# A change to a kernel

A Trainium2 kernel in raw Bass. Each change is traced through the code before it is run; then its result is given, and at the end why.

## The inputs

From the reference program:

~~~python
D_MODEL = 2048
BATCH = 1
SEQ = 256
DEPTH = 1
DEC_BATCH = 8
DEC_SEQ = 1
PAST_LEN = 2048
PAGE_SIZE = 128
N_MEM = 256
CHUNK = 128
GMLP_GROUPS = 6
GMLP_GROUP_DIM = 128
GMLP_WIDTH = GMLP_GROUPS * GMLP_GROUP_DIM
POOL_WINDOWS = (2, 4, 8, 16)
POOL_GROUPS = len(POOL_WINDOWS)
POOL_GROUP_DIM = 192
POOL_WIDTH = POOL_GROUPS * POOL_GROUP_DIM
POOL_STATE = max(POOL_WINDOWS) - 1
XA_HEADS = 4
XA_HEAD_DIM = 128
XA_WIDTH = XA_HEADS * XA_HEAD_DIM
N_BRANCHES = 3
IN_WIDTH = 2 * GMLP_WIDTH + POOL_WIDTH + XA_WIDTH + N_BRANCHES * D_MODEL
SPLITS = (GMLP_WIDTH, 2 * GMLP_WIDTH, 2 * GMLP_WIDTH + POOL_WIDTH,
          2 * GMLP_WIDTH + POOL_WIDTH + XA_WIDTH)
N_EXPERT_GROUPS = 4
EXPERTS_PER_GROUP = 8
N_EXPERTS = N_EXPERT_GROUPS * EXPERTS_PER_GROUP
TOP_K = 2
D_EXPERT = 512
EPS = 1e-6
kernel_name = "hybrid_gmlp_pool_memxattn_hmoe_step"
_drawn_inputs = setup_inputs
def setup_inputs(seed: int = 0) -> dict:
    key = jax.random.key(seed)
    ks = iter(jax.random.split(key, 48))
    f32 = jnp.float32
    def nrm(shape, scale):
        return jax.random.normal(next(ks), shape, f32) * scale
    def gain(shape):
        return 1.0 + 0.05 * jax.random.normal(next(ks), shape, f32)
    G, E = N_EXPERT_GROUPS, EXPERTS_PER_GROUP
    return {
        "x_prompt": nrm((BATCH, SEQ, D_MODEL), 1.0),
        "x_sample": nrm((DEC_BATCH, DEC_SEQ, D_MODEL), 1.0),
        "mem_prompt": nrm((BATCH, N_MEM, D_MODEL), 1.0),
        "cache_mem_k": nrm((DEPTH, DEC_BATCH, N_MEM, XA_HEADS, XA_HEAD_DIM), 1.0),
        "cache_mem_v": nrm((DEPTH, DEC_BATCH, N_MEM, XA_HEADS, XA_HEAD_DIM), 1.0),
        "state_pool": nrm((DEPTH, DEC_BATCH, POOL_STATE, POOL_WIDTH), 1.0),
        "g_mix": gain((DEPTH, D_MODEL)),
        "w_in": nrm((DEPTH, D_MODEL, IN_WIDTH), D_MODEL ** -0.5),
        "ln_v_g": gain((DEPTH, GMLP_WIDTH)),
        "ln_v_b": nrm((DEPTH, GMLP_WIDTH), 0.02),
        "w_s": nrm((DEPTH, GMLP_GROUPS, CHUNK, CHUNK), CHUNK ** -0.5),
        "b_s": gain((DEPTH, GMLP_GROUPS, CHUNK)),
        "w_pool": nrm((DEPTH, POOL_GROUPS, POOL_GROUP_DIM, POOL_GROUP_DIM), POOL_GROUP_DIM ** -0.5),
        "pool_scale": gain((DEPTH, POOL_WIDTH)),
        "g_mem": gain((DEPTH, D_MODEL)),
        "w_mkv": nrm((DEPTH, D_MODEL, 2 * XA_WIDTH), D_MODEL ** -0.5),
        "w_br_a": nrm((DEPTH, GMLP_WIDTH, D_MODEL), GMLP_WIDTH ** -0.5),
        "w_br_b": nrm((DEPTH, POOL_WIDTH, D_MODEL), POOL_WIDTH ** -0.5),
        "w_br_c": nrm((DEPTH, XA_WIDTH, D_MODEL), XA_WIDTH ** -0.5),
        "w_o": nrm((DEPTH, D_MODEL, D_MODEL), D_MODEL ** -0.5),
        "g_ffn": gain((DEPTH, D_MODEL)),
        "w_rg": nrm((DEPTH, D_MODEL, G), D_MODEL ** -0.5),
        "b_rg": nrm((DEPTH, G), 0.01),
        "w_re": nrm((DEPTH, G, D_MODEL, E), D_MODEL ** -0.5),
        "b_re": nrm((DEPTH, G, E), 0.01),
        "w_gate": nrm((DEPTH, G, E, D_MODEL, D_EXPERT), D_MODEL ** -0.5),
        "w_up": nrm((DEPTH, G, E, D_MODEL, D_EXPERT), D_MODEL ** -0.5),
        "w_down": nrm((DEPTH, G, E, D_EXPERT, D_MODEL), D_EXPERT ** -0.5),
        "g_final": gain((D_MODEL,)),
    }
def setup_inputs(seed=0):
    import zlib
    import numpy as np
    out = dict(_drawn_inputs(seed))
    spreads = {}
    factors = {'ln_v_b': 2.935, 'b_re': 8.39}
    for name, (base, spread) in spreads.items():
        noise = np.random.default_rng([zlib.crc32(name.encode()), seed]).standard_normal(out[name].shape)
        drawn = base * np.exp(spread * noise) if base else spread * noise
        out[name] = __import__('jax').numpy.asarray(drawn.astype(out[name].dtype))
    for name, factor in factors.items():
        out[name] = (out[name] * factor).astype(out[name].dtype)
    return out
~~~

## The kernel

This version passes the check below. Parts that the changes do not touch are left out, as marked.

~~~python
import concourse.bass as bass
from concourse import mybir
from contextlib import ExitStack
F32 = mybir.dt.float32
F32R = mybir.dt.float32r
BF16 = mybir.dt.bfloat16
I32 = mybir.dt.int32
ALU = mybir.AluOpType
ACT = mybir.ActivationFunctionType
AX = mybir.AxisListType
P = 128
D = 2048
KT = D // P
TP, TS = 256, 8
T = TP + TS
TILES = ((0, P), (P, P), (TP, TS))
# ... lines 17 to 28 left out
SCALE = float(DH) ** -0.5
CAP = 32
EPR = 4
ROUNDS = NX // EPR
CHUNK = 4096
CC = CHUNK // KT
FAR = 16384
N_MKV, N_Z, N_GRP = 8, 22, 8
N_OUT = N_Z + 8 * N_GRP
N_UNIT = N_MKV + N_OUT + KT
PIECES = 2
Z_COLS = (768, 1024, 1280, 2304, 2560, 1536, 1792, 2048, 0, 256, 512)
GATE_COL = 2816
Z_V, Z_Q, Z_P, Z_U, Z_G = 8, 14, 18, 24, 30
Z_O = Z_G + 6 * N_GRP
Z_END = Z_O + 16
EARLY = (2, 3, 1, 9, 4)
CPR = 24
CREDIT = 8
# ... lines 48 to 56 left out
JOINT, QUARTER = 4, 4
K_JOINT = KT - JOINT
_n = 0
def _span(count):
    global _n
    _n += count
    return _n - count
# ... lines 64 to 76 left out
A_SO = _span(1)
A_HO[2] = _span(1)
A_OT = _span(1)
# ... lines 80 to 100 stand in the diff
    (x_prompt, x_sample, x_cols, mem_prompt, mem_cols, k_cols, cache_v, state_cols, gain_cols, dense_units, ln_v_g, ln_v_b,
     w_s_cols, b_s, pool_blocks, router_cols, b_rg, b_re, expert_chunks, g_final) = io
    (y_prompt, y_sample, new_k, new_v, new_st_p, new_st_s, new_gv) = outs
    ctx = ExitStack()
    with ctx:
        def sb(name, n, dt=F32):
            return ctx.enter_context(nc.sbuf_tensor(name, [P, n], dt))
        def sem(name):
            return ctx.enter_context(nc.semaphore(name))
        arena = -(-nc.sbuf_base // 32) * 32
        ring = sb("ring", 4 * CHUNK + P)
        x_all = sb("x_all", 3 * D)
        trunk = sb("trunk", 3 * KT * T)
        side = sb("side", 17424 + CHUNK)
        ident = sb("ident", P)
        small = sb("small", 304)
        npass_i = sb("npass_i", 1, I32)
        bank = [ctx.enter_context(nc.psum_tensor(f"bank{i}", [P, 512], F32)) for i in range(8)]
        def view(t, at, *dims):
            n = 1
            for d in dims:
                n *= d
            v = t[:, at:at + n]
            if len(dims) == 1:
                return v
# ... lines 126 to 132 stand in the diff
        x_rows = view(trunk, 0, 2, D)
        mem_rows = view(trunk, 2 * KT * T, 2, D)
        mem_squares = view(trunk, KT * T + 2 * BW, D)
        stA = view(trunk, 2 * KT * T, 6, 272)
        stB = view(trunk, 2 * KT * T + 1632, 6, 272)
        u_tmp = view(trunk, 2 * KT * T + 3264, 3, T)
# ... lines 139 to 152 stand in the diff
        Pp = [[view(side, at + b * 512 + t * NM, NM) for t in range(2)] for b in range(2)]
# ... lines 154 to 238 left out
        lg = view(side, at, 3, 36)
# ... lines 240 to 269 left out
        wr = view(side, at, KT, 36)
        lgb = view(side, at + 576, 36)
# ... lines 272 to 274 left out
        spread_g = view(side, at, P)
        at += P
        assert at <= 17424 + CHUNK, at
        acc2 = view(trunk, 2 * CHUNK, 2, D)
# ... lines 279 to 296 stand in the diff
        mx = view(small, 272, NH, 2)
        negm = view(small, 280, NH, 2)
# ... lines 299 to 312 left out
        state_in, router_in, gfin_in = sem("state_in"), sem("router_in"), sem("gfin_in")
        cache_in = [sem(f"cache{i}_in") for i in range(6)]
        kv_out, gv_out, st_out, y_out = sem("kv_out"), sem("gv_out"), sem("st_out"), sem("y_out")
        z_ready, z_done = sem("z_ready"), sem("z_done")
        aux_ready, aux_done = sem("aux_ready"), sem("aux_done")
        br_ready, merged = sem("br_ready"), sem("merged")
# ... lines 319 to 323 left out
        ck_used, cv_used = sem("ck_used"), sem("cv_used")
# ... lines 325 to 340 stand in the diff
        e_used, p_ready, p_step, silu_done, h_ready, y_ready = (
            sem("e_used"), sem("p_ready"), sem("p_step"), sem("silu_done"), sem("h_ready"), sem("y_ready"))
        sq_done, f_var, f_sqrt, f_rms = sem("sq_done"), sem("f_var"), sem("f_sqrt"), sem("f_rms")
        cidx_step, half_full, acc2_in, spread_ok = sem("cidx_step"), sem("half_full"), sem("acc2_in"), sem("spread_ok")
# ... lines 345 to 366 left out
        def _(sp):
# ... lines 368 to 393 left out
            for n in range(5 - N_MKV, N_Z + 2):
# ... lines 395 to 435 left out
                if n == 15:
                    values_load(2)
                    values_load(3)
                    sp.wait_ge(aux_ready, A_SS + 1)
# ... lines 440 to 445 left out
            with sp.Fori(0, N_GRP - 1) as g:
                for u in range(2, 10):
                    sp.wait_ge(*lo_after(N_Z + u - 2, g))
# ... lines 449 to 456 stand in the diff
                sp.dma_start(words(c, n0, n1, first).rearrange("p (o n) -> p o n", o=1), src).then_inc(signal, 16)
            def one_load(c, round_of, first=False):
# ... lines 459 to 476 left out
            for n in range(N_OUT - 6, N_OUT + 16):
                next_unit(N_MKV + n)
                if n == N_OUT - 6:
                    sp.wait_ge(aux_done, A_PL + 6)
                    sp.dma_start(wr, router_cols).then_inc(router_in, 16)
# ... lines 482 to 506 stand in the diff
            half_load(10, 0, half0_full)
            sp.wait_ge(*lo_after(N_OUT + 14))
# ... lines 509 to 512 left out
            sp.wait_ge(*lo_after(N_OUT + 15))
# ... lines 514 to 517 left out
# ... lines 518 to 525 stand in the diff
# ... lines 526 to 534 left out
            for c in range(11, 11 + HALVED):
                sp.wait_ge(half_used, c - 10)
# ... lines 537 to 542 stand in the diff
# ... lines 543 to 573 left out
            for i in range(4):
                t, cols = i // 2, slice(i % 2 * 1024, (i % 2 + 1) * 1024)
# ... lines 576 to 578 left out
# ... lines 579 to 585 stand in the diff
            nc.gpsimd.memset(ident[:, :], 0.0).then_inc(pool_chain, 1)
            pool.wait_ge(pool_chain, 1)
            nc.gpsimd.affine_select(out=ident[:, :], in_=ident[:, :], compare_op=ALU.not_equal, fill=1.0, base=0,
                                    pattern=[[-1, P]], channel_multiplier=1).then_inc(id_ok, 1)
# ... lines 590 to 596 stand in the diff
# ... lines 597 to 600 left out
# ... lines 601 to 613 stand in the diff
# ... lines 614 to 662 left out
        def _(act):
            act.dma_start(gains, gain_cols).then_inc(gcol_in, 16)
            chain = [0]
            def link(ins):
                chain[0] += 1
                ins.then_inc(act_chain, 1)
                act.wait_ge(act_chain, chain[0])
# ... lines 670 to 719 left out
            nc.scalar.activation(rx, ssx, ACT.Sqrt, scale=1.0 / D, bias=eps_col).then_inc(x_sqrt, 1)
# ... lines 721 to 727 left out
# ... lines 728 to 739 stand in the diff
                    act.wait_ge(aux_done, A_VR + 2)
                ps = bank[2 + (A_SC[hd] + TURN) % AUX]
                for t in range(2):
                    ins = nc.scalar.activation(Pp[hd % 2][t],
                                               ps[:, t * NM:(t + 1) * NM], ACT.Exp, bias=negm[:, hd, t:t + 1],
                                               scale=SCALE, accum_out=rs[:, hd, t:t + 1])
# ... lines 746 to 812 left out
            def branch_high(i):
                j0, j1 = BR_PARTS[i]
                nc.scalar.activation(br_hi[:, j0:j1, :], brT[:, j0:j1, :], ACT.Copy).then_inc(br_hi_done, 1)
# ... lines 816 to 823 left out
            with act.Fori(1, N_GRP) as g:
# ... lines 825 to 859 stand in the diff
                with act.Fori(0, ROUNDS) as r:
                    it = k * ROUNDS + r
                    act.wait_ge(e_used, it * CPR + (CREDIT + 8))
                    nc.scalar.activation(hs, bank[0][:, :], ACT.Silu, scale=slot_rms).then_inc(silu_done, 1)
                    for n in range(4):
# ... lines 865 to 867 left out
                        nc.scalar.activation(y[:, n % 2, :], bank[2 + n][:, :], ACT.Copy).then_inc(y_ready, 1)
                        if n == 0:
                            nc.scalar.activation(ssf[:, 2:3], eps_col, ACT.Sqrt)
                        for t, (p0, p1, _, _) in enumerate(ACC):
                            if n == 3:
                                break
# ... lines 874 to 880 stand in the diff
                act.wait_ge(fin_ready, t + 1)
                nc.scalar.activation(y[p0:p1, 0, :], bank[2 + t][p0:p1, :], ACT.Square, scale=D ** -0.5,
                                     accum_out=ssf[p0:p1, t:t + 1]).then_inc(fin_sq, 1)
                act.wait_ge(fin_sq, t + 1)
                nc.scalar.activation(rx[p0:p1, t:t + 1], ssf[p0:p1, t:t + 1], ACT.Sqrt,
                                     bias=ss_most[p0:p1, t:t + 1]).then_inc(f_sqrt, 1)
            act.wait_ge(f_rms, 2)
            nc.scalar.activation(acc2[:, 1, 1024:1536], acc2[:, 1, 1024:1536], ACT.Copy, scale=rx[:, 1:2]).then_inc(ya_final, 1)
# ... lines 889 to 891 left out
        def _(dve):
            chain = [0]
            def link(ins):
                chain[0] += 1
                ins.then_inc(dve_chain, 1)
                dve.wait_ge(dve_chain, chain[0])
            def take(job):
                dve.wait_ge(aux_ready, job + 1)
                return bank[2 + (job + TURN) % AUX]
# ... lines 901 to 1160 left out
            with dve.Fori(1, N_GRP) as g:
                for u in range(2, 8):
# ... lines 1163 to 1207 stand in the diff
                return a.unsqueeze(2).to_broadcast([P, 3, n])
# ... lines 1209 to 1236 left out
            link(V.tensor_tensor(oh2, t8, oh1, ALU.subtract))
# ... lines 1238 to 1247 stand in the diff
                dve.wait_ge(p_step, count)
# ... lines 1249 to 1253 left out
            for jj, (b, signal, count) in enumerate(((7, first_turned, 1), (5, aux_ready, A_E + 1))):
# ... lines 1255 to 1261 stand in the diff
            link(V.tensor_scalar(thr2, thr, npf[:, 0:1], None, ALU.is_lt))
            link(V.tensor_reduce(npf[:, 1:2], thr2, AX.X, ALU.add))
            V.tensor_copy(npass_i[:, :], npf[:, 1:2]).then_inc(np_ready, 1)
            def take_gather(q, base, job):
                dve.wait_ge(aux_ready, base + (A_E + job + 1))
# ... lines 1267 to 1273 left out
            with dve.Fori(0, npass) as k:
                with dve.Fori(0, ROUNDS) as r:
                    it = k * ROUNDS + r
                    def add(n, job):
# ... lines 1278 to 1284 stand in the diff
                                        ALU.mult).then_inc(even_taken, 1)
                        dve.wait_ge(aux_ready, it * JPR + (A_E + q + 1))
# ... lines 1287 to 1290 left out
                    dve.wait_ge(acc_ready, 2)
# ... lines 1292 to 1298 stand in the diff
                    slot_hot(pos[:, :, bass.ds(r * EPR + EPR, EPR)], it + 2)
                    dve.wait_ge(comb_ok, 1)
                    slot_weights(bass.ds(r * EPR + EPR, EPR))
                    for q in range(3):
                        dve.wait_ge(g_ready, it * 4 + (q + 1))
                        V.tensor_copy(g_sb[:, q * 512:(q + 1) * 512], bank[6 + q % 2][:, :]).then_inc(g_taken, 1)
# ... lines 1305 to 1315 left out
                V.tensor_scalar(cidx, cidx, float(CAP), None, ALU.add).then_inc(cidx_step, 1)
                dve.wait_ge(cidx_step, k + 1)
            dve.wait_ge(sq_done, npass * (9 * ROUNDS) + 1)
# ... lines 1319 to 1328 stand in the diff
                V.reciprocal(rx[p0:p1, t:t + 1], rx[p0:p1, t:t + 1]).then_inc(f_rms, 1)
                dve.wait_ge(f_rms, t + 1)
            def scale(t, c0, c1):
# ... lines 1332 to 1339 stand in the diff
            scale_last(0).then_inc(y_final, 1)
            root(1)
            scale(1, 0, 1024).then_inc(y_final, 1)
# ... lines 1343 to 1346 left out
        def _(pe):
            mm, tr = nc.tensor.matmul, nc.tensor.transpose
            def aux(job):
                if job >= AUX:
                    pe.wait_ge(aux_done, job - AUX + 1)
                return bank[2 + (job + TURN) % AUX]
            def z(n):
                if n >= 2:
                    pe.wait_ge(z_done, n - 1)
                return bank[n % 2]
# ... lines 1357 to 1531 left out
            with pe.Fori(1, N_GRP) as g:
                for u in range(6):
# ... lines 1534 to 1561 stand in the diff
            for u in range(JOINT):
# ... lines 1563 to 1578 stand in the diff
                    if u == JOINT - 1:
                        ins.then_inc(z_ready, 1)
# ... lines 1581 to 1639 stand in the diff
                    n = TILES[t][1]
                    ins = mm(bank[b][:, 2 * P:2 * P + 1], P01f[0:n, t, :], rh[0:n, t:t + 1], start=t == 0, stop=t == 2)
                return ins
            pe.wait_ge(p_step, 1)
# ... lines 1644 to 1654 stand in the diff
                    return bank[7 - q % 2]
                def scatter_late():
                    pe.wait_ge(y_ready, it * 4 + 1)
# ... lines 1658 to 1674 stand in the diff
                        if t == 0:
# ... lines 1676 to 1681 stand in the diff
# ... lines 1682 to 1684 left out
                        ins.then_inc(aux_ready, 1)
# ... lines 1686 to 1704 left out
                    if c == 19:
# ... lines 1706 to 1711 stand in the diff
# ... lines 1712 to 1792 left out
        rows = mkv[4 * m * P:4 * (m + 1) * P, 512:1024]
        out[NH + m] = rows.reshape(4, P, 512).transpose(1, 0, 2).reshape(P, KT, P)
    for n in range(N_Z):
        c0 = Z_COLS[n // 2] + n % 2 * P
# ... lines 1797 to 1804 left out
    last = wo[:, K_JOINT * P:].reshape(JOINT, QUARTER, P, JOINT, P)
# ... lines 1806 to 1821 left out
    blocks = [full[kb * P:(kb + 1) * P, k * P:(k + 1) * P] for k, ks in enumerate(POOL_IN) for kb in ks]
    return np.ascontiguousarray(np.stack(blocks, axis=1))
def constant_columns(inputs):
    import numpy as np
    cols = [np.asarray(inputs[g]).reshape(KT, P).T for g in ("g_mix", "g_mem", "g_ffn")]
    cols.append(np.asarray(inputs["pool_scale"]).reshape(GG, P).T)
    cols.append(np.broadcast_to(np.asarray(inputs["w_s"])[0, :, 0, 0], (P, GG)))
    return np.concatenate(cols, axis=1)
# ... lines 1830 to 1838 left out
    arrays, ins, outs = {}, [], []
# ... lines 1840 to 1862 left out
~~~

## The check

Each version is built for the chip and then run in the instruction-level simulator with its race detector on. The run must end, and the outputs must be finite and agree with the reference within bounds. A version can fail by a data race, a semaphore race, a deadlock, NaN or inf, wrong values, a read of memory that it has not written, or a refusal by the build. The simulator fills memory that was never written with NaN and refuses most reads of bytes that still belong to an earlier tile.

## Change 1, to the kernel above

~~~diff
--- before.py
+++ after.py
@@ -80,21 +80,19 @@
 A_HO[3] = _span(1)
 A_MX = _span(5)
 A_PL = _span(6)
-A_O = _span(KT - 1)
-A_LT = _span(1)
-A_LAST = _span(1)
-A_POS = _span(1)
 A_E = _n
 AUX, TURN = 5, 4
 JPR = 22
 BR_PARTS = ((12, 16), (0, 6), (6, 12))
 JOB_LATE, JOB_PW, JOB_H, JOB_NEXT, JOB_S = 8, 11, 12, 13, (14, 17, 20)
-S0, G0 = 96, 32
+S0, G0 = 96, 65
 KS = 65
 HALVED = 3
 ACC = ((0, P, 0, P), (0, P, P, P), (S0, S0 + TS, TP - S0, S0 + TS))
-HRING = 4
+SLOT = 3 * P
 LG = 36
+TURNS = 12
+TURNED_AHEAD = 9
 POOL_IN = ((0, 1), (0, 1, 2), (1, 2), (3, 4), (3, 4, 5), (4, 5))
 N_PB = sum(len(ks) for ks in POOL_IN)
 def branch_kernel(nc, io, outs):
@@ -126,7 +124,6 @@
             names = "abc"[:len(dims)]
             pat = f"p ({' '.join(names)}) -> p {' '.join(names)}"
             return v.rearrange(pat, **dict(zip(names, dims)))
-        x = view(x_all, 0, 3, D)
         brT = view(trunk, KT * T, KT, T)
         memT = view(trunk, 2 * KT * T, KT, NM)
         xT = view(x_all, 0, KT, T)
@@ -139,14 +136,12 @@
         ln_sq = view(trunk, 2 * KT * T, BW)
         at = 0
         xs_rows, squares = view(side, 0, D), view(side, D, D)
+        hcol = view(x_all, 0, KT, SLOT)
+        xr = x_all.rearrange("p (j t c) -> p t j c", j=KT, t=3)
+        sq, sq_sum, sq_last = view(side, 0, 2, SLOT), view(side, 2 * SLOT, SLOT), view(side, 3 * SLOT, SLOT)
         vN = view(side, 0, 3, BW)
         vT = view(side, 3 * BW, GG, T)
         diff = view(side, 3 * BW, GG, T)
-        hcol = view(side, 0, HRING, T)
-        h_squares = view(side, 4 * T, T)
-        lgT = view(side, 5 * T, T)
-        fold = view(side, 6 * T, LG)
-        sq_rows = view(side, 6 * T + LG, 3, P)
         at = 4096
         kvV = view(side, at + 1024, 2, 512)
         diag = view(side, at + 1024, 5, P)
@@ -279,18 +274,18 @@
         xgT = view(side, 0, KT, P)
         P01 = trunk[:, CHUNK + 3 * D + KT * P:].rearrange("p (t e c) -> p t e c", t=3, e=EPR)
         P01f = view(trunk, CHUNK + 3 * D + KT * P, 3, P)
-        g_row = x_all[G0:G0 + 1, 2 * D:3 * D]
+        g_row = xr[G0:G0 + 1, 2, :, :]
         g_sb = view(side, 2 * P, 1536)
-        hrow = x_all.rearrange("p (t j c) -> p t j c", t=3, j=KT)
         def acc(t, c0, c1):
-            return acc2[:, t, c0:c1] if t < 2 else x[S0:S0 + TS, 2, c0:c1]
+            return acc2[:, t, c0:c1] if t < 2 else xr[S0:S0 + TS, 2, c0 // P:c1 // P, :]
+        def like(t, v):
+            return v if t < 2 else v.rearrange("p (j c) -> p j c", c=P)
         gains, gmixc, gmemc, gffnr = view(small, 0, 60), view(small, 0, KT), view(small, 16, KT), view(small, 32, KT)
         pscale = view(small, 48, GG)
         w00 = view(small, 54, GG)
         ss_all, r_all = view(small, 60, 5), view(small, 68, 5)
         one_d, ss_part, slot_rms = view(small, 230, 1), view(small, 231, 3), view(small, 234, 1)
         ssm, ssx, ssh = view(small, 60, 2), view(small, 62, 3), view(small, 65, 3)
-        ssk = view(small, 136, 3, KT)
         eps_col, ssf, ss_most = view(small, 244, 1), view(small, 245, 3), view(small, 248, 3)
         ssh4 = view(small, 259, 3, 4)
         rm, rx, rh = view(small, 68, 2), view(small, 70, 3), view(small, 73, 3)
@@ -325,16 +320,16 @@
         diff_ready, pad_ok = sem("diff_ready"), sem("pad_ok")
         s_ready, dg_ready = sem("s_ready"), sem("dg_ready")
         merge_step = sem("merge_step")
-        sq_blk, h_var, h_sqrt, hsq_ready, rows_last, wr_ok, lt_ok, lgt_ready, hsq_done = (
-            sem("sq_blk"), sem("h_var"), sem("h_sqrt"), sem("hsq_ready"), sem("rows_last"), sem("wr_ok"),
-            sem("lt_ok"), sem("lgt_ready"), sem("hsq_done"))
+        sq_blk, sq_added, h_sqrt, sq_ready, wr_ok, sq_zero, ss_ready = (
+            sem("sq_blk"), sem("sq_added"), sem("h_sqrt"), sem("sq_ready"), sem("wr_ok"), sem("sq_zero"), sem("ss_ready"))
+        turned, rows_in, pos_ready = sem("turned"), sem("rows_in"), sem("pos_ready")
         lg_ready, ht_ready, ht_done = sem("lg_ready"), sem("ht_ready"), sem("ht_done")
         joint_used, comb_ok, den_ready, den_inverse = sem("joint_used"), sem("comb_ok"), sem("den_ready"), sem("den_inverse")
         pads_ok, qp_ready, u_used, ext_ready = sem("pads_ok"), sem("qp_ready"), sem("u_used"), sem("ext_ready")
         wsT_ok, zero_ok = sem("wsT_ok"), sem("zero_ok")
         raw_full = [sem("raw0_full"), sem("raw1_full")]
         hi_done, lo_done, br_split, br_hi_done = sem("hi_done"), sem("lo_done"), sem("br_split"), sem("br_hi_done")
-        sp_step, xcol_in = sem("sp_step"), [sem("xcol0_in"), sem("xcol1_in")]
+        sp_step, xcol_in = sem("sp_step"), sem("xcol_in")
         lg_exp_in, lg_exp = sem("lg_exp_in"), sem("lg_exp")
         acc_ready, x_zero = sem("acc_ready"), sem("x_zero")
         tri_ok, sel_ready, np_ready = sem("tri_ok"), sem("sel_ready"), sem("np_ready")
@@ -449,8 +444,6 @@
                     if u == 6:
                         sp.sem_inc(sp_step, 1)
                     unit_load(sp, bass.ds(g * 8 + (N_MKV + N_Z + u), 1), u % 2)
-            def residual(k):
-                sp.dma_start(hcol[:, k % HRING:k % HRING + 2, :], x_cols[:, k:k + 2, :]).then_inc(xcol_in[k // 2 % 2], 16)
             def words_of(c, n0, n1, round_of, signal, first=False):
                 at = place(c)[1]
                 src = chunk_v[:, c, round_of, n0:n1] if c // 2 == PAIRS - 1 else pair_v[:, c // 2, round_of, at + n0:at + n1]
@@ -482,25 +475,15 @@
                     sp.dma_start(lgb[:, 0:NG], row(b_rg[0], P)).then_inc(router_in, 16)
                     sp.dma_start(lgb[:, NG:36], row(b_re[0].rearrange("g e -> (g e)"), P)).then_inc(router_in, 16)
                     first_load(0)
-                if n == N_OUT - 4:
-                    residual(0)
-                    residual(2)
+                if N_OUT - 6 < n < N_OUT - 1:
+                    js = slice((n - N_OUT + 5) * 4, (n - N_OUT + 6) * 4)
+                    sp.dma_start(hcol[:, js, 0:T], x_cols[:, js, :]).then_inc(xcol_in, 16)
                 if n >= N_OUT:
                     k = n - N_OUT
                     if k == 3:
                         sp.wait_ge(merged, 2 + 2 * N_GRP)
-                    if k >= 6 and k % 2 == 0:
-                        sp.wait_ge(aux_ready, A_O + k - 4)
-                        sp.wait_ge(lg_ready, k // 2 - 2)
-                        residual(k - 2)
-                    if k == 2:
-                        sp.wait_ge(x_zero, 1)
-                        sp.dma_start(g_row, g_final.rearrange("(o n) -> o n", o=1)).then_inc(gfin_in, 16)
                     if 3 <= k < 3 + 2 * len(EARLY) and k % 2:
                         first_load(EARLY[k // 2 - 1])
-            sp.wait_ge(aux_ready, A_O + KT - 4)
-            sp.wait_ge(lg_ready, KT // 2 - 2)
-            residual(KT - 2)
             def half_load(c, half, signal):
                 words_of(c, half * (CHUNK // 2), (half + 1) * (CHUNK // 2), slice(0, 1), signal, True)
             sp.wait_ge(joint_used, 1)
@@ -518,8 +501,10 @@
             sp.wait_ge(z_ready, Z_END)
             half_load(STAGED, 1, full[PAIR_SLOT[STAGED // 2]])
             first_load(8)
-            sp.wait_ge(rows_last, 1)
-            sp.dma_start(x[S0:S0 + TS, 2, :], x[0:TS, 2, :]).then_inc(acc2_in, 16)
+            def sample_rows():
+                sp.wait_ge(rows_in, TURNS)
+                sp.dma_start(xr[S0:S0 + TS, 2, :, :], xr[0:TS, 2, :, :]).then_inc(acc2_in, 16)
+                sp.dma_start(g_row, g_final.rearrange("(o j c) -> o j c", o=1, c=P)).then_inc(gfin_in, 16)
             def pair_after(q, p, base, of_round):
                 if p is not None:
                     sp.wait_ge(e_used, base + (p + 1))
@@ -537,6 +522,8 @@
                 half_load(c, 0, late_half)
                 sp.wait_ge(e_used, CREDIT + (c - 10))
                 half_load(c, 1, second_in[c // 2] if c % 2 else full[PAIR_SLOT[c // 2]])
+                if c == 11:
+                    sample_rows()
             for c in range(11 + HALVED, 21):
                 first_after(c, c - 11 if c < 17 else c - 10)
             for c in (21, 22, 23):
@@ -579,7 +566,7 @@
                 sp.dma_start(y_prompt[0, t * P:(t + 1) * P, cols], acc2[:, t, cols]).then_inc(y_out, 16)
             sp.wait_ge(y_final, 5)
             sp.wait_ge(ya_final, 2)
-            sp.dma_start(y_sample[:, 0, :], acc(2, 0, D)).then_inc(y_out, 16)
+            sp.dma_start(y_sample[:, 0, :].rearrange("b (j c) -> b j c", c=P), acc(2, 0, D)).then_inc(y_out, 16)
             sp.wait_ge(y_out, 80)
         @block.gpsimd
         def _(pool):
@@ -590,7 +577,7 @@
             nc.gpsimd.memset(ones_0, 1.0).then_inc(ones_ok, 1)
             nc.gpsimd.memset(spread_g, 0.0).then_inc(spread_ok, 1)
             pool.wait_ge(spread_ok, 1)
-            nc.gpsimd.memset(spread_g[G0:G0 + 1, :], 1.0).then_inc(spread_ok, 1)
+            nc.gpsimd.memset(spread_g[64:96, :], 1.0).then_inc(spread_ok, 1)
             pool.wait_ge(spread_ok, 2)
             pool.wait_ge(z_ready, N_MKV)
             nc.gpsimd.memset(ppad_flat, 0.0).then_inc(zero_ok, 1)
@@ -601,13 +588,12 @@
             nc.gpsimd.affine_select(out=wsT, in_=wsT, compare_op=ALU.is_ge, fill=0.0, base=0,
                                     pattern=[[0, GG], [1, P]], channel_multiplier=-1).then_inc(wsT_ok, 1)
             pool.wait_ge(aux_ready, A_SO + 1)
-            nc.gpsimd.memset(x[:, 2, :], 0.0).then_inc(x_zero, 1)
+            nc.gpsimd.memset(hcol[:, :, T:SLOT], 0.0).then_inc(x_zero, 1)
             pool.wait_ge(router_in, 48)
+            nc.gpsimd.memset(side[:, 0:4 * SLOT], 0.0).then_inc(sq_zero, 1)
             nc.gpsimd.tensor_tensor(wr, wr, gffnr.unsqueeze(2).to_broadcast([P, KT, 36]), ALU.mult).then_inc(wr_ok, 1)
             pool.wait_ge(br_ready, 2 * N_GRP)
             pool.wait_ge(merged, 2 + 2 * N_GRP)
-            nc.gpsimd.memset(lgT, 0.0).then_inc(lt_ok, 1)
-            nc.gpsimd.tensor_tensor(fold, ident[:, 0:LG], ident[:, 64:64 + LG], ALU.add).then_inc(lt_ok, 1)
             nc.gpsimd.memset(comb, 0.0).then_inc(tri_ok, 1)
             nc.gpsimd.memset(sel4, 0.0).then_inc(tri_ok, 1)
             nc.gpsimd.iota(cut2, pattern=[[1, NE]], base=2 - (NE - 1), channel_multiplier=0,
@@ -728,12 +714,12 @@
             xn_high(3)
             take_kv(6)
             take_kv(7)
-            def row_squares(k):
-                act.wait_ge(aux_ready, A_O + k + 1)
-                ps = bank[2 + (A_O + k + TURN) % AUX]
-                for t, (_, n) in enumerate(TILES):
-                    nc.scalar.activation(sq_rows[0:n, t, :], ps[0:n, t * P:(t + 1) * P], ACT.Square, scale=D ** -0.5,
-                                         accum_out=ssk[0:n, t, k:k + 1]).then_inc(sq_blk, 1)
+            def column_squares(k):
+                act.wait_ge(z_done, Z_O + k + 1)
+                if k > 2:
+                    act.wait_ge(sq_added, k - 2)
+                out = sq[:, k % 2, 0:T] if k else sq_sum[:, 0:T]
+                nc.scalar.activation(out, hcol[:, k, 0:T], ACT.Square).then_inc(sq_blk, 1)
             def exp_head(hd):
                 act.wait_ge(negm_ready, hd + 1 + (hd > 1))
                 if hd == 0:
@@ -825,35 +811,26 @@
                 for u in range(8):
                     gate_unit(g, u)
             nc.scalar.activation(rm, rm, ACT.Sqrt)
+            act.wait_ge(sq_zero, 1)
             for k in range(K_JOINT):
                 split_hi(k % 2, raw_count(N_OUT + k + 2), (z_ready, Z_O + k + 1))
-                row_squares(k)
+                column_squares(k)
             for u in range(JOINT - 2):
                 split_hi(u % 2, raw_count(N_OUT + K_JOINT + u + 2), (joint_used, u + 1))
             for k in range(K_JOINT, KT - 1):
-                act.wait_ge(sq_blk, 3 * k)
-                row_squares(k)
-            act.wait_ge(lg_ready, KT // 2)
-            act.wait_ge(lt_ok, 1)
-            nc.scalar.activation(lgT[64:64 + LG, :], bank[7][64:64 + LG, 0:T], ACT.Copy).then_inc(lgt_ready, 1)
-            act.wait_ge(h_var, 1)
-            nc.scalar.activation(rh, ssh, ACT.Sqrt, bias=eps_col).then_inc(h_sqrt, 1)
-            act.wait_ge(x_zero, 1)
-            for k in range(K_JOINT + 1, KT):
-                job = A_O + k if k < KT - 1 else A_LAST
-                act.wait_ge(aux_ready, job + 1)
-                ps = bank[2 + (job + TURN) % AUX]
-                nc.scalar.activation(x[0:TS, 2, k * P:(k + 1) * P], ps[0:TS, 2 * P:3 * P], ACT.Copy)
-                ins = nc.scalar.activation(x[:, 0:2, k * P:(k + 1) * P], ps[:, 0:2 * P].rearrange("p (t c) -> p t c", t=2), ACT.Copy)
-            ins.then_inc(rows_last, 1)
+                column_squares(k)
+            act.wait_ge(ss_ready, 1)
+            nc.scalar.activation(rh, bank[4][:, 0:3], ACT.Sqrt, bias=eps_col).then_inc(h_sqrt, 1)
+            for i in range(TURNS):
+                act.wait_ge(turned, i + 1)
+                nc.scalar.activation(x_all[:, i * 512:(i + 1) * 512], bank[i % 4][:, :], ACT.Copy).then_inc(rows_in, 1)
             act.wait_ge(lg_exp_in, 1)
             nc.scalar.activation(r4[0], r4[0], ACT.Exp).then_inc(lg_exp, 1)
-            act.wait_ge(z_ready, Z_END)
             act.wait_ge(lg_exp_in, 2)
             nc.scalar.activation(r1[5], r1[5], ACT.Exp).then_inc(lg_exp, 1)
             act.wait_ge(e_used, CREDIT + STAGED + 1)
             for t in range(2):
-                nc.scalar.activation(acc2[:, t, :], x[:, t, :], ACT.Copy).then_inc(acc_ready, 1)
+                nc.scalar.activation(acc2[:, t, :].rearrange("p (j c) -> p j c", c=P), xr[:, t, :, :], ACT.Copy).then_inc(acc_ready, 1)
             act.wait_ge(np_ready, 1)
             npass = act.value_load(npass_i[0:1, 0:1], min_val=1, max_val=9)
             with act.Fori(0, npass) as k:
@@ -874,7 +851,7 @@
                             q = 3 * n + t
                             act.wait_ge(aux_done, it * JPR + (A_E + JOB_S[n] + t + 1))
                             act.wait_ge(sq_done, it * 9 + (q + 1))
-                            nc.scalar.activation(y[p0:p1, 1 - n % 2, :], acc(t, n * 512, (n + 1) * 512), ACT.Square,
+                            nc.scalar.activation(like(t, y[p0:p1, 1 - n % 2, :]), acc(t, n * 512, (n + 1) * 512), ACT.Square,
                                                  scale=D ** -0.5, accum_out=ssh4[p0:p1, t, n:n + 1]).then_inc(sq_done, 1)
             act.wait_ge(f_var, 1)
             for t, (p0, p1, _, _) in enumerate(ACC):
@@ -1163,45 +1140,37 @@
                     split_lo(N_Z + u, g)
                 for b in range(2):
                     merge(g, b)
-            def take_rows(k):
-                ps = take(A_O + k)
-                dve.wait_ge(sq_blk, 3 * (k + 1))
-                cols = slice(k * P, (k + 1) * P)
-                V.tensor_copy(x[0:TS, 2, cols], ps[0:TS, 2 * P:3 * P])
-                V.tensor_copy(x[:, 0:2, cols], ps[:, 0:2 * P].rearrange("p (t c) -> p t c", t=2)).then_inc(aux_done, 1)
-            dve.wait_ge(x_zero, 1)
             def add_residual(k):
-                ps = bank[k % 2] if k < K_JOINT + 2 else bank[2 + (A_O + k + TURN) % AUX]
-                dve.wait_ge(xcol_in[k // 2 % 2], 16 * (k // 4 + 1))
+                ps = bank[k % 2] if k < K_JOINT + 2 else bank[2 + k % 2]
                 dve.wait_ge(z_ready, Z_O + k + 1)
-                V.tensor_tensor(hcol[:, k % HRING, :], hcol[:, k % HRING, :], ps[:, 0:T], ALU.add).then_inc(z_done, 1)
+                V.tensor_tensor(hcol[:, k, 0:T], hcol[:, k, 0:T], ps[:, 0:T], ALU.add).then_inc(z_done, 1)
+            def add_squares(k):
+                dve.wait_ge(sq_blk, k + 1)
+                if k > 1:
+                    dve.wait_ge(sq_added, k - 1)
+                V.tensor_tensor(sq_sum[:, 0:T], sq_sum[:, 0:T], sq[:, k % 2, 0:T], ALU.add).then_inc(sq_added, 1)
+            dve.wait_ge(xcol_in, 64)
             for k in range(K_JOINT):
                 add_residual(k)
                 split_lo(N_OUT + k + 2)
-                take_rows(k)
+                if k:
+                    add_squares(k)
             for u in range(2, JOINT):
                 split_lo(N_OUT + K_JOINT + u)
-            for k in range(K_JOINT, KT - 1):
+            add_residual(K_JOINT)
+            for k in range(K_JOINT + 1, KT - 1):
                 add_residual(k)
-            take_rows(K_JOINT)
+                add_squares(k - 1)
             add_residual(KT - 1)
             dve.wait_ge(z_done, Z_O + KT)
-            V.tensor_tensor(h_squares, hcol[:, (KT - 1) % HRING, :], hcol[:, (KT - 1) % HRING, :], ALU.mult).then_inc(hsq_ready, 1)
-            dve.wait_ge(sq_blk, 3 * (KT - 1))
-            link(V.tensor_reduce(ss_part, ssk[:, :, 0:KT - 1], AX.X, ALU.add))
-            dve.wait_ge(lg_ready, KT // 2)
-            dve.wait_ge(lt_ok, 1)
-            V.tensor_copy(lgT[0:LG, :], bank[7][0:LG, 0:T]).then_inc(lgt_ready, 1)
-            dve.wait_ge(hsq_done, 1)
-            V.tensor_tensor(ssh, bank[0][:, 0:3], ss_part, ALU.add).then_inc(h_var, 1)
+            V.tensor_tensor(sq_last[:, 0:T], hcol[:, KT - 1, 0:T], hcol[:, KT - 1, 0:T], ALU.mult).then_inc(sq_ready, 1)
             dve.wait_ge(router_in, 48)
             dve.wait_ge(tri_ok, 9)
             dve.wait_ge(h_sqrt, 1)
             link(V.reciprocal(rh, rh))
-            dve.wait_ge(aux_ready, A_LT + 1)
-            ps = bank[2 + (A_LT + TURN) % AUX]
+            dve.wait_ge(lg_ready, KT)
             for t in range(3):
-                ins = V.scalar_tensor_tensor(out=lg[:, t, :], in0=ps[:, t * LG:(t + 1) * LG], scalar=rh[:, t:t + 1], in1=lgb,
+                ins = V.scalar_tensor_tensor(out=lg[:, t, :], in0=bank[7][:, t * LG:(t + 1) * LG], scalar=rh[:, t:t + 1], in1=lgb,
                                              op0=ALU.mult, op1=ALU.add)
             link(ins)
             def over(a, n):
@@ -1238,10 +1207,8 @@
             link(V.tensor_tensor(e2, oh1, esel, ALU.mult))
             link(V.tensor_reduce(m1, e2, AX.X, ALU.add))
             link(V.tensor_tensor(e2, oh2, esel, ALU.mult))
-            dve.wait_ge(rows_last, 1)
-            dve.nop().then_inc(aux_done, JOINT)
-            ps = take(A_POS)
-            ps_pos = ps[:, 0:96].rearrange("p (t x) -> p t x", t=3)
+            dve.wait_ge(pos_ready, 1)
+            ps_pos = bank[6][:, 0:96].rearrange("p (t x) -> p t x", t=3)
             def slot_hot(places, count):
                 V.tensor_tensor(P01, places.unsqueeze(3).to_broadcast([P, 3, EPR, CAP]),
                                 cidx.unsqueeze(1).unsqueeze(1).to_broadcast([P, 3, EPR, CAP]), ALU.is_equal).then_inc(p_step, 1)
@@ -1255,7 +1222,6 @@
                 dve.wait_ge(signal, count)
                 V.tensor_scalar(xgT[:, jj, :], bank[b][:, 0:P], gffnr[:, jj:jj + 1], None, ALU.mult).then_inc(first_taken, 1)
             link(V.tensor_copy(pos[:, :, 0:NX], ps_pos))
-            dve.nop().then_inc(aux_done, 1)
             dve.wait_ge(tot_ready, 1)
             V.tensor_reduce(npf[:, 0:1], bank[4][:, 0:NX], AX.X, ALU.max).then_inc(aux_done, 1)
             dve.wait_ge(aux_done, A_E + 1)
@@ -1278,7 +1244,7 @@
                         for t, (p0, p1, _, _) in enumerate(ACC):
                             dve.wait_ge(aux_ready, it * JPR + (A_E + job + t + 1))
                             xv = acc(t, n * 512, (n + 1) * 512)
-                            V.tensor_tensor(xv, xv, bank[7 - (job + t) % 2][p0:p1, :], ALU.add).then_inc(aux_done, 1)
+                            V.tensor_tensor(xv, xv, like(t, bank[7 - (job + t) % 2][p0:p1, :]), ALU.add).then_inc(aux_done, 1)
                     for q in range(1, 8):
                         dve.wait_ge(even_turned, it * 7 + q)
                         V.tensor_scalar(xgT[:, 2 * q, :], bank[7][:, 0:P], gffnr[:, 2 * q:2 * q + 1], None,
@@ -1292,7 +1258,7 @@
                     dve.wait_ge(acc2_in, 16)
                     for t, (p0, p1, _, _) in enumerate(ACC):
                         dve.wait_ge(aux_ready, it * JPR + (A_E + JOB_LATE + t + 1))
-                        V.tensor_copy(acc(t, 3 * 512, D), bank[2 + t][p0:p1, :]).then_inc(aux_done, 1)
+                        V.tensor_copy(acc(t, 3 * 512, D), like(t, bank[2 + t][p0:p1, :])).then_inc(aux_done, 1)
                     dve.wait_ge(aux_ready, it * JPR + (A_E + JOB_PW + 1))
                     V.tensor_copy(PwT, bank[7 - JOB_PW % 2][:, 0:T]).then_inc(aux_done, 1)
                     dve.wait_ge(p_ready, 1)
@@ -1319,10 +1285,10 @@
             link(V.tensor_reduce(ss_most, ssh4[:, :, 0:3], AX.X, ALU.add))
             V.tensor_scalar(ss_most, ss_most, EPS, None, ALU.add).then_inc(f_var, 1)
             for t, (p0, p1, _, _) in enumerate(ACC):
-                V.tensor_tensor(acc(t, 0, 1024), acc(t, 0, 1024), g_sb[p0:p1, 0:1024], ALU.mult)
+                V.tensor_tensor(acc(t, 0, 1024), acc(t, 0, 1024), like(t, g_sb[p0:p1, 0:1024]), ALU.mult)
             dve.wait_ge(g_ready, npass * (4 * ROUNDS))
             for t, (p0, p1, _, _) in enumerate(ACC):
-                link(V.tensor_tensor(acc(t, 1024, 1536), acc(t, 1024, 1536), bank[0][p0:p1, :], ALU.mult))
+                link(V.tensor_tensor(acc(t, 1024, 1536), acc(t, 1024, 1536), like(t, bank[0][p0:p1, :]), ALU.mult))
             def root(t):
                 p0, p1, _, _ = ACC[t]
                 dve.wait_ge(f_sqrt, t + 1)
@@ -1332,8 +1298,8 @@
                 return V.tensor_scalar(acc(t, c0, c1), acc(t, c0, c1), rx[:, t:t + 1], None, ALU.mult)
             def scale_last(t):
                 p0, p1, _, _ = ACC[t]
-                return V.scalar_tensor_tensor(out=acc(t, 1536, D), in0=bank[2 + t][p0:p1, :], scalar=rx[p0:p1, t:t + 1],
-                                              in1=g_sb[p0:p1, 1024:1536], op0=ALU.mult, op1=ALU.mult)
+                return V.scalar_tensor_tensor(out=acc(t, 1536, D), in0=like(t, bank[2 + t][p0:p1, :]), scalar=rx[p0:p1, t:t + 1],
+                                              in1=like(t, g_sb[p0:p1, 1024:1536]), op0=ALU.mult, op1=ALU.mult)
             root(0)
             scale(0, 0, 1024).then_inc(y_final, 1)
             scale(0, 1024, 1536)
@@ -1534,28 +1500,25 @@
                     gates(g, u)
                 branches(g)
             pe.wait_ge(merged, 2 * N_GRP)
-            def out_rows(k):
-                ps = aux(A_O + k if k < KT - 1 else A_LAST)
+            def logits(k):
                 pe.wait_ge(z_done, Z_O + k + 1)
-                for t, (t0, cnt) in enumerate(TILES):
-                    ins = tr(ps[0:cnt, t * P:(t + 1) * P], hcol[:, k % HRING, t0:t0 + cnt], ident[:, :])
-                ins.then_inc(aux_ready, 1)
-            def logits(m):
-                for i in range(2):
-                    k = 2 * m + i
-                    pe.wait_ge(z_done, Z_O + k + 1)
-                    ins = mm(bank[7][64 * i:64 * i + LG, 0:T], wr[:, k, :], hcol[:, k % HRING, :], start=m == 0, stop=m == KT // 2 - 1)
+                for t in range(3):
+                    ins = mm(bank[7][:, t * LG:(t + 1) * LG], hcol[:, k, t * P:(t + 1) * P], wr[:, k, :], start=False,
+                             stop=k == KT - 1 and t == 2)
                 ins.then_inc(lg_ready, 1)
             def beside(k):
                 def rows(j):
                     if k == 0 and j >= KT - 2:
                         pe.wait_ge(merged, 2 * N_GRP + j + 3 - KT)
+                    if k == 1 and j == 8:
+                        mm(bank[7][:, 0:3 * LG], ident[:, :], hcol[:, 0, T:T + 3 * LG], start=True, stop=False)
                     if k and j == 8:
-                        out_rows(k - 1)
-                    if k and k % 2 == 0 and j == 12:
-                        logits(k // 2 - 1)
+                        logits(k - 1)
                 return rows
             pe.wait_ge(wr_ok, 1)
+            pe.wait_ge(x_zero, 1)
+            pe.wait_ge(merged, 2 * N_GRP + 1)
+            mm(bank[4][:, 0:3], ident[:, :], hcol[:, 0, T:T + 3], start=True, stop=False)
             for k in range(K_JOINT):
                 three_products(z(Z_O + k), k % 2, mg_hi, mg_lo, 0, KT, lo_after(N_OUT + k),
                                beside(k)).then_inc(z_ready, 1)
@@ -1563,16 +1526,13 @@
                 b, lo = u % 2, lo_after(N_OUT + K_JOINT + u)
                 for i in range(JOINT):
                     k = K_JOINT + i
-                    if u == 0:
-                        joint = z(Z_O + k) if i < 2 else aux(A_O + k)
-                    else:
-                        joint = bank[k % 2] if i < 2 else bank[2 + (A_O + k + TURN) % AUX]
+                    joint = bank[i]
+                    if u == 0 and i < 2:
+                        pe.wait_ge(z_done, Z_O + k - 1)
                     if i % 2 == 0:
                         pe.wait_ge(lo[0], lo[1] + (i // 2 + 1 - PIECES))
                     for jj in range(QUARTER):
                         j, at = QUARTER * u + jj, QUARTER * i + jj
-                        if u == JOINT - 1 and i == JOINT - 1 and jj == 2:
-                            out_rows(KT - 2)
                         mm(joint[:, 0:T], w_hi[b][:, at, :], mg_hi[:, j, :], start=j == 0, stop=False)
                         mm(joint[:, 0:T], w_hi[b][:, at, :], mg_lo[:, j, :], start=False, stop=False)
                         ins = mm(joint[:, 0:T], w_lo[b][:, at, :], mg_hi[:, j, :], start=False, stop=j == KT - 1)
@@ -1581,59 +1541,62 @@
                     elif i == JOINT - 1:
                         ins.then_inc(joint_used, 1)
                     if u == 0 and i == 1:
-                        out_rows(K_JOINT - 1)
-                    if u == 0 and i == 2:
-                        logits(K_JOINT // 2 - 1)
-                    if u == JOINT - 1 and i == 1:
-                        out_rows(K_JOINT)
+                        logits(K_JOINT - 1)
                     if u == JOINT - 1 and i == 2:
-                        out_rows(K_JOINT + 1)
-                        logits(K_JOINT // 2)
+                        logits(K_JOINT)
+            def turn(i):
+                if i >= 4:
+                    pe.wait_ge(rows_in, i - 3)
+                for b in range(4):
+                    k, t = divmod(4 * i + b, 3)
+                    ins = tr(bank[i % 4][:, b * P:(b + 1) * P], hcol[:, k, t * P:(t + 1) * P], ident[:, :])
+                ins.then_inc(turned, 1)
+            def square_sums(part, last=False):
+                for t in range(3):
+                    ins = mm(bank[4][:, t:t + 1], part[:, t * P:(t + 1) * P], one_d, start=False, stop=last and t == 2)
+                return ins
             def stay_busy(n, b=1):
                 for _ in range(n):
                     mm(bank[b][:, 0:P], ident[:, :], ident[:, :], start=True, stop=True)
-            pe.wait_ge(z_done, Z_O + KT - 1)
-            stay_busy(2, 0)
-            logits(KT // 2 - 1)
-            pe.wait_ge(hsq_ready, 1)
-            for t in (2, 0, 1):
-                t0, cnt = TILES[t]
-                ins = mm(bank[0][0:cnt, t:t + 1], h_squares[:, t0:t0 + cnt], one_d, start=True, stop=True)
-            ins.then_inc(hsq_done, 1)
-            ps = aux(A_LT)
-            pe.wait_ge(lgt_ready, 2)
-            pe.wait_ge(lt_ok, 2)
-            for t, (t0, cnt) in enumerate(TILES):
-                ins = mm(ps[0:cnt, t * LG:(t + 1) * LG], lgT[0:64 + LG, t0:t0 + cnt], fold[0:64 + LG, :], start=True, stop=True)
-            ins.then_inc(aux_ready, 1)
-            out_rows(KT - 1)
-            stay_busy(16)
+            logits(K_JOINT + 1)
+            logits(K_JOINT + 2)
+            pe.wait_ge(sq_added, KT - 3)
+            square_sums(sq_sum)
+            logits(KT - 1)
+            pe.wait_ge(sq_blk, KT - 1)
+            square_sums(sq[:, 0, :])
+            pe.wait_ge(sq_ready, 1)
+            square_sums(sq_last, True).then_inc(ss_ready, 1)
+            for i in range(TURNED_AHEAD):
+                turn(i)
+            stay_busy(4, 5)
             pe.wait_ge(sel_ready, 2)
             pe.wait_ge(tri_ok, 9)
-            ps = aux(A_POS)
+            ps = bank[6]
             mm(ps[:, 0:3 * NX], tri, sel4[:, 0:3 * NX], start=True, stop=False)
             for u in range(2):
                 ins = mm(ps[:, (u + 1) * NX:3 * NX].rearrange("p (t x) -> p t x", x=NX), ones,
                          self_[:, u, :].unsqueeze(1).to_broadcast([P, 2 - u, NX]), start=False, stop=u == 1)
-            ins.then_inc(aux_ready, 1)
+            ins.then_inc(pos_ready, 1)
             for u in range(3):
                 ins = mm(bank[4][:, 0:NX], ones, self_[:, u, :], start=u == 0, stop=u == 2)
             ins.then_inc(tot_ready, 1)
-            pe.wait_ge(rows_last, 1)
-            pe.wait_ge(gfin_in, 16)
+            for i in range(TURNED_AHEAD, TURNS):
+                turn(i)
+            pe.wait_ge(rows_in, 2)
             def gather(q, base, job):
                 pe.wait_ge(aux_done, base + (A_E + job - 1))
                 ps = bank[7 - job % 2]
                 for jj in range(2):
                     for t in range(3):
                         n = (P, P, KS)[t]
-                        ins = mm(ps[:, jj * P:(jj + 1) * P], hrow[0:n, t, 2 * q + jj, :], P01f[0:n, t, :],
+                        ins = mm(ps[:, jj * P:(jj + 1) * P], xr[0:n, t, 2 * q + jj, :], P01f[0:n, t, :],
                                  start=t == 0, stop=t == 2)
                 ins.then_inc(aux_ready, 1)
             def gather_row(j, b):
                 for t in range(3):
                     n = (P, P, KS)[t]
-                    ins = mm(bank[b][:, 0:P], hrow[0:n, t, j, :], P01f[0:n, t, :], start=t == 0, stop=t == 2)
+                    ins = mm(bank[b][:, 0:P], xr[0:n, t, j, :], P01f[0:n, t, :], start=t == 0, stop=t == 2)
                 return ins
             def gather_roots(b):
                 for t in range(3):
@@ -1644,11 +1607,13 @@
             for jj, (b, signal) in enumerate(((7, first_turned), (5, aux_ready))):
                 for t in range(3):
                     n = (P, P, KS)[t]
-                    ins = mm(bank[b][:, 0:P], hrow[0:n, t, jj, :], P01f[0:n, t, :], start=t == 0, stop=t == 2)
+                    ins = mm(bank[b][:, 0:P], xr[0:n, t, jj, :], P01f[0:n, t, :], start=t == 0, stop=t == 2)
                 ins.then_inc(signal, 1)
-            pe.wait_ge(spread_ok, 2)
             pe.wait_ge(half0_full, 48)
+            pe.wait_ge(rows_in, 9)
             pe.wait_ge(first_taken, 1)
+            def blocks(v):
+                return v.rearrange("p (j c) -> p j c", c=P)
             def expert_round(it, first):
                 def eaux(q):
                     pe.wait_ge(aux_done, it * JPR + (A_E + q - 1))
@@ -1658,17 +1623,19 @@
                     if first:
                         pe.wait_ge(acc2_in, 16)
                         for t, (_, _, _, cnt) in enumerate(ACC):
-                            mm(bank[2 + t][0:cnt, :], ident[:, 0:cnt], x[:, t, 3 * 512:D], start=True, stop=True).then_inc(aux_ready, 1)
+                            mm(blocks(bank[2 + t][0:cnt, :]), ident[:, 0:cnt], xr[:, t, 12:16, :], start=True, stop=True).then_inc(aux_ready, 1)
                         return
                     for t, (_, _, t0, cnt) in enumerate(ACC):
                         mm(bank[2 + t][0:cnt, :], PwT[:, t0:t0 + cnt], y[:, 1, :], start=False,
                            stop=True).then_inc(aux_ready, 1)
                 def last_columns(t):
                     cnt = ACC[t][3]
-                    rows = acc2[:, t, 3 * 512:D] if t < 2 else x[:, 2, 3 * 512:D]
-                    mm(bank[2 + t][0:cnt, :], ident[:, 0:cnt], rows, start=True, stop=False)
+                    if t < 2:
+                        mm(bank[2 + t][0:cnt, :], ident[:, 0:cnt], acc2[:, t, 3 * 512:D], start=True, stop=False)
+                    else:
+                        mm(blocks(bank[2 + t][0:cnt, :]), ident[:, 0:cnt], xr[:, 2, 12:16, :], start=True, stop=False)
                 def final_gain(q, b):
-                    return mm(bank[b][:, :], spread_g, x[:, 2, q * 512:(q + 1) * 512], start=True, stop=True)
+                    return mm(blocks(bank[b][:, :]), spread_g, xr[:, 2, 4 * q:4 * q + 4, :], start=True, stop=True)
                 def scatter(n):
                     for t, (_, _, t0, cnt) in enumerate(ACC):
                         ps = eaux(JOB_S[n] + t)
@@ -1676,6 +1643,8 @@
                             pe.wait_ge(y_ready, it * 4 + (n + 2))
                         mm(ps[0:cnt, :], PwT[:, t0:t0 + cnt], y[:, n % 2, :], start=True, stop=True).then_inc(aux_ready, 1)
                 for c in range(CPR):
+                    if first and 1 <= c < 8:
+                        pe.wait_ge(rows_in, (6 * c + 5) // 4 + 1)
                     if 1 <= c < 8:
                         pe.wait_ge(aux_done, it * JPR + (A_E + c))
                         gather_row(2 * c, 7).then_inc(even_turned, 1)
@@ -1706,6 +1675,8 @@
                         pe.wait_ge(aux_done, it * JPR + (A_E + JOB_LATE + 3))
                         last_columns(0)
                     if c == 14:
+                        pe.wait_ge(spread_ok, 2)
+                        pe.wait_ge(gfin_in, 16)
                         pe.wait_ge(aux_done, it * JPR + (A_E + JOB_PW + 1))
                         final_gain(0, 6).then_inc(g_ready, 1)
                         final_gain(1, 7).then_inc(g_ready, 1)
~~~

### Trace

**Step 1. The hunks in order.**
- Constants: A_O, A_LT, A_LAST and A_POS go (15+1+1+1 = 18 jobs). G0 goes from 32 to 65. SLOT = 384, TURNS = 12 and TURNED_AHEAD = 9 are new.
- Views: hcol moves from side to x_all as (16, 384). xr is the (t, j, c) view of x_all. sq, sq_sum and sq_last take side words 0..1536.
- g_row, acc and `like`: g_row is row 65 of t = 2; acc(2) uses xr.
- Semaphores: sq_added, sq_ready, sq_zero, ss_ready, turned, rows_in and pos_ready are new; xcol_in becomes one semaphore.
- SP: four x_cols loads, and sample_rows (two DMAs) at c == 11.
- Pool: spread_g rows 64..95; memset of hcol columns T:SLOT; memset of side 0..1536.
- ACT: column_squares, root from bank 4, twelve copies, reshaped acc copies.
- DVE: add_squares, joint banks 2 and 3, logits from bank 7, pos from bank 6, `like`.
- PE: seeded banks 7 and 4, logits, turn, square_sums, xr operands, gfin_in wait moved to c == 14.

**Step 2. Does the in-place turn address the same bytes?** x_all has 3·2048 = 6144 words, and 16·384 = 6144. `turn(i)` takes block 4i+b, with k, t = divmod(4i+b, 3), at word k·384+t·128 = (4i+b)·128. ACT writes `x_all[:, i*512:(i+1)*512]`, the same four blocks. For i=0 these are (0,0),(0,1),(0,2),(1,0); for i=5, 20..23, beginning (6,2); for i=11, 44..47, ending (15,2). xr reads block 3j+t. The layout agrees.

**Step 3. Can a turn overwrite hcol that is still being read?** ACT waits `turned`, which follows all logits and square sums on PE. PE has waited sq_blk 15 and `sq_ready`, the latter raised by DVE's last hcol read. Closed by `pe.wait_ge(sq_ready, 1)`.

**Step 4. Square sums.** ACT k=0 writes sq_sum, k=1 writes slot 1 and k=2 slot 0. k=3 waits sq_added 1, which frees slot 1; k=14 waits 12, which frees slot 0. DVE adds k=1..11 in the first loop, then 12 and 13 at k=13 and 14: thirteen increments, equal to KT-3. Column 14 stays in slot 0, and `pe.wait_ge(sq_blk, KT - 1)` covers it. Column 15 is sq_last. Columns 264..383 are zero from the side memset, and ACT waits sq_zero. Each DVE add after the first waits for its predecessor. The counts hold.

**Step 5. Written bits in banks 7 and 4.** Bank 7 gets start=True over columns 0..107 from hcol[0] words 264..371, inside the zeroed tail. Bank 4 gets columns 0..2 the same way. PE waits x_zero first. Later groups use start=False and add onto zero. No second start=True falls in either bank before its readers: bank 4's next is the totals, after sel_ready 2, and DVE reaches that only after `h_sqrt`. SP's `aux_done, A_PL + 6` precedes wr and hence wr_ok, so the earlier aux banks are released.

**Step 6. Joint banks.** k=12,13,14,15 go to banks 0,1,2,3. DVE reads bank[k%2] for 12 and 13, and bank[2+k%2] = 2 and 3 for 14 and 15. The match is exact.

**Step 7. Aux counts.** The eighteen jobs vanish from aux_ready, and from aux_done through take_rows, `dve.nop().then_inc(aux_done, JOINT)` and the single nop. A_E falls by the same 18. Every printed use is relative to A_E.

**Step 8. Is there a cycle at the split turns?** PE issues turns 0..8, then waits sel_ready 2, then issues 9..11. ACT waits for all twelve before `lg_exp_in`. If DVE needed lg_exp before raising sel_ready, the three engines would lock. The sel_ready and lg_exp_in lines on DVE are left out. This stays open as a possibility.

**Step 9. Are gathers ahead of their rows?** The first two gathers need blocks 0..5, hence turns 0 and 1: `rows_in, 2`. At c=1 blocks reach 11, so the wait is 3; at c=4, 29 gives 8; at c=7, 47 gives 12. Bank 0's last turn is 8, covered by `rows_in, 9`. Bank 1's is 9, covered by the wait of 11 at c=6, if its first expert use is at c=8 as the silu credit suggests.

**Step 10. Overwritten x_all at the new times.** The Pool memset now reaches words below 4096 after A_SO+1, and the x_cols loads come before the last group ends. xT is one earlier view there; its last reader and any other view are in left-out lines. Not settled.

**Step 11. The gain row.** SP issues, with no wait between:
`sp.dma_start(xr[S0:S0 + TS, 2, :, :], xr[0:TS, 2, :, :]).then_inc(acc2_in, 16)`
`sp.dma_start(g_row, ...).then_inc(gfin_in, 16)`.
The second writes partition 65, t=2, all 16 blocks. Which accesses touch that partition before gfin_in is waited? The gathers take 65 partitions, 0..64, so they miss it. The first-round scatter_late does
`pe.wait_ge(acc2_in, 16)` and then `mm(blocks(bank[2 + t][0:cnt, :]), ident[:, 0:cnt], xr[:, t, 12:16, :], ...)`.
At t=2 the moving operand is all 128 partitions of blocks 12..15, partition 65 included.

**Step 12. Is that read after the gfin_in wait?** The wait now stands at c == 14, beside the wait for aux_done of JOB_PW+1 = 12 jobs. The late jobs are 8, 9 and 10, and aux_ready counts in job order, so scatter_late is issued before job 11 and before that wait. The old wait, `pe.wait_ge(gfin_in, 16)` ahead of all gathers, is removed. Does acc2_in stand in for it? The Trainium skill (DMA: Bandwidth & Descriptors) says DMAs on one queue are not ordered by completion and only the full semaphore count shows that data landed; here the unawaited DMA is also the later one. PE's rows_in waits cover only ACT's copies, which precede both DMAs. Nothing printed orders the write of partition 65, words of j=12..15, against the PE read.

**Step 13. Would the value be wrong?** Row 65 goes through the identity to output row 65, while DVE takes rows 96..103. Old bytes there are zeros and new ones are the finite gains, so neither NaN nor a wrong output arises. It remains an unordered read and write of the same SBUF bytes.

**Step 14. Other new operands.** spread_g rows 64..95 multiply row 65 and zero rows, so the broadcast is right. `spread_g[64:96, :]` starts on a quadrant. `like` only reshapes 512 or 1024 columns into blocks of 128. The final y_sample source is matched in shape.

**Step 15. Weighing.** The unordered pair of step 12 exists on every schedule. The cycle of step 8 and the lifetimes of step 10 rest on unseen lines and rank below it. The expected failure is a data race between the g_final DMA into partition 65 and the late-column matmul of the first round.

Verdict before the run: it fails with a data race (chance of passing: 12 in 100).

### Result

The version failed with a data race.

~~~text
RaceCondition: Single-core race (core 0)
READ(x_all) without proper synchronization with prior op WRITE(x_all) that updates gfin_in to 16, but this READ only waited on gfin_in >= 0. The prior op is SDMA packets on HWDGE queue of SP (qSPDynamicHW) engines 0,1,2,3,4,5,6,7,8,9,10,11,12,13,14,15 (#173 on engine 0).
Prior Instruction I-352 :  SP DMACopy out=[dt.float32@x_all_set+399616:[[6144, 1], [384, 16], [1, 128]]] in=[dt.float32@in_g_final_set:[[128, 16], [1, 1], [1, 128]]] queue=qSPDynamicHW mode=Copy oob_is_err=True cce_op=AluOpType.bypass single_packet=False ant_dge_precooked=False  update:S[gfin_in]+=16
Current Instruction I-6280 :  PE Matmult out=[dt.float32@bank4_set:[[512, 104], [1, 512]]] in=[dt.float32@x_all_set+4864:[[6144, 128], [384, 4], [1, 128]], dt.float32@ident_set:[[128, 128], [1, 104]]] start_tensor_calc=True stop_tensor_calc=True tile_size=(128, 128) tile_position=(0, 0)  update:S[aux_ready]++1
~~~

## Trying a fix

Step 12 found it. The WRITE is the `g_row` DMA: 399616 = 65·6144 + 256. The READ is the first `scatter_late` matmul at t=2: 4864 = 12·384 + 256, into bank4. It needs `gfin_in` beside `acc2_in`; the c == 14 wait comes too late.

~~~diff
--- before.py
+++ after.py
@@ -1623,4 +1623,5 @@
                     if first:
                         pe.wait_ge(acc2_in, 16)
+                        pe.wait_ge(gfin_in, 16)
                         for t, (_, _, _, cnt) in enumerate(ACC):
                             mm(blocks(bank[2 + t][0:cnt, :]), ident[:, 0:cnt], xr[:, t, 12:16, :], start=True, stop=True).then_inc(aux_ready, 1)
~~~

The full count of 16 shows that the gain row has landed before the matmul reads all 128 partitions. SP issues that DMA straight after the one behind `acc2_in`, on which PE waits already, so no new cycle arises. Gathers stop at partition 64, and `last_columns` and `final_gain` come later on PE. The early lifetimes in x_all seem to have passed, since the simulator reached the first round; a later fault hidden behind the race is the remaining risk. Chance of passing: 83 in 100.

The patched version passed the check.

The run confirms that the added wait cures the fault for the check; the patched version was not run on a chip. Turn split, in-place turn and moved DMAs all stay. Given up is the overlap of the gain-row DMA with the first-round late-column matmuls. The wait at `c == 14` stays and is now redundant: the message shows the read with only `gfin_in >= 0` waited on, so `scatter_late` comes before that wait. The place of `last_columns(2)` rests on left-out calls.

## Why change 1 failed

The rule comes from the message and from the Trainium skill (DMA: Bandwidth & Descriptors): only the full semaphore count, not a partial one, shows that a DMA's data landed. Before the change, the `gfin_in` wait ahead of the gathers protected this read. By the code a chip's result would not change: `ident[:, 0:cnt]` sends partition 65 only to output row 65, and DVE takes rows 96 to 103.

On a chip. Only the checker objects to this; by the code and the pages no harm to the result on a chip follows (not run).

The trace in hindsight. The forecast of the trace was right, and steps 11 and 12 decided it.

Step 7 is false in "Every printed use is relative to A_E". Printed uses also include `A_SS + 1`, `A_PL + 6`, `A_VR + 2`, `A_SO + 1` and `A_SC[hd] + TURN`. Their spans are counted before the removed ones, so these values do not change. The 18 removed jobs recount correctly as 12 + 1 + 4 + 1 on `aux_done`.

Step 12's placing of `scatter_late` is an inference, since its call is left out; the message confirms it, as the read had waited on `gfin_in >= 0` only. Step 9's first expert use at c=8 is a guess from the silu credit. Steps 8 and 10 rested on left-out lines. The patched version keeps both places and passes, which settles the cycle and the x_all lifetimes for the simulator only.

To carry over. When a semaphore wait is moved later in a kernel, list every read and write of the bytes the DMA writes, including reads by full 128-partition matmul operands whose extra rows are discarded, and check that each one between the old and the new place of the wait is ordered by some other wait.
